# A change to a kernel

A Trainium2 kernel in raw Bass. Each change is traced through the code before it is run; then its result is given, and at the end why.

## The inputs

From the reference program:

~~~python
D_MODEL = 1024
BATCH = 1
SEQ = 256
DEPTH = 2
N_A = DEPTH // 2
N_B = DEPTH - N_A
CONV_W = 3
HEAD_DIM = 64
N_HEADS = D_MODEL // HEAD_DIM
N_KV_HEADS = 4
GROUP = N_HEADS // N_KV_HEADS
WINDOW = 128
BLOCK = 128
ROT_DIM = HEAD_DIM // 4
ROPE_THETA = 500000.0
D_FF = ((8 * D_MODEL // 3 + 255) // 256) * 256
EPS = 1e-6
NEG = -1e30
N_MIXERS = 2
DN_HEADS = 8
DN_HEAD_DIM = 128
DN_DIM = DN_HEADS * DN_HEAD_DIM
DN_CONV = 4
DN_CHUNK = 64
DN_IN = 4 * DN_DIM + 2 * DN_HEADS
MB_HEADS = 8
MB_HEAD_DIM = D_MODEL // MB_HEADS
MB_DIM = MB_HEADS * MB_HEAD_DIM
MB_BLOCK = 256
MB_TOPK = 3
MB_QCHUNK = 16
D_FF_2 = 4 * D_MODEL
RMS_EPS = 1e-6
N_DN_LAYERS = (DEPTH + 1) // 2
N_MB_LAYERS = DEPTH // 2
_drawn_inputs = setup_inputs
def setup_inputs(seed=0):
    out = dict(first_inputs(seed))
    for name, value in second_inputs(seed + 1).items():
        if name != "x":
            out[name + "_2"] = value
    return out
def setup_inputs(seed=0):
    import zlib
    import numpy as np
    out = dict(_drawn_inputs(seed))
    spreads = {}
    factors = {'b_sinks': 3.48,
     'mix_norm_g_2': 5.634,
     'mlp_norm_g_2': 11.23,
     'dn_out_norm_g_2': 8.0,
     'final_norm_g_2': 7.666}
    for name, (base, spread) in spreads.items():
        noise = np.random.default_rng([zlib.crc32(name.encode()), seed]).standard_normal(out[name].shape)
        drawn = base * np.exp(spread * noise) if base else spread * noise
        out[name] = __import__('jax').numpy.asarray(drawn.astype(out[name].dtype))
    for name, factor in factors.items():
        out[name] = (out[name] * factor).astype(out[name].dtype)
    return out
~~~

## The kernel

This version passes the check below. Parts that the changes do not touch are left out, as marked.

~~~python
from contextlib import ExitStack
import concourse.bass as bass
from concourse import mybir
ALU = mybir.AluOpType
ACT = mybir.ActivationFunctionType
F32 = mybir.dt.float32
F32R = mybir.dt.float32r
U8 = mybir.dt.uint8
X = mybir.AxisListType.X
P = 128
T = 256
NT = T // P
D = 1024
KC = D // P
FF = 2816
NF = FF // P
FF2 = 4096
NM = FF2 // P
# ... lines 19 to 24 left out
NHD = 8
SW_SCALE = HD ** -0.5
MB_SCALE = DH ** -0.5
RING = 6
RAW = 3
AHEAD = 4
BODY = RING
U_MIX = 0
U_MIXO = U_MIX + 3 * KC
U_FF = [U_MIXO + KC, 0]
U_KV = U_FF[0] + 3 * NF
U_Q = U_KV + 4
U_O = U_Q + KC
U_FF[1] = U_O + KC
U_DN = U_FF[1] + 3 * NF
U_DNO = U_DN + 4 * NHD
U_MLP = [U_DNO + KC, 0]
U_MB = U_MLP[0] + 2 * NM
U_MBV = U_MB + 2 * NHD
# ... lines 44 to 47 left out
G_A, G_F0, G_F1, G_KV, G_B, G_X0, G_X1, G_M0, G_M1 = [KC * n for n in range(9)]
G_CONV = 9 * KC
C_ID, C_INCL, C_STRICT, C_NEG, C_ONE = [P * n for n in range(5)]
# ... lines 51 to 56 left out
DN_STRAIGHT = 3 * BODY
W_SG, W_HX = 0, 3 * T
W_CSB, W_CU, W_Y = 6 * T, 8 * T, 10 * T
W_QTOK, W_QT, W_KDUP, W_KT, W_V, W_RT = 0, 2048, 4096, 5120, 6144, 6656
W_S, W_PT = 7168, 7168 + 3 * 768
W_MQK, W_MV = 0, 4096
W_QKV, W_Z, W_GRP = 0, 24 * T, 32 * T
# ... lines 64 to 72 stand in the diff
        CORE_BODY += [("pe", f"zT{_l - 1}"), ("dve", f"zT{_l - 1}_copy")]
    CORE_BODY += [("pe", f"d{_l}"), ("dve", f"x{_l}" if _l < LEVELS - 1 else "z_last")]
# ... lines 75 to 84 stand in the diff
    mine = [(s, k) for e, s, k in CORE_ORDER if e == engine]
    return mine.index((step, g)) + 1
def val(static, i, per):
    return static if i is None else i * per + static
def turns(eng, first, n, body, step):
    whole = n // body
    if whole > 1:
        with eng.Fori(0, whole) as i:
            for js in range(first, first + body):
                step(js, i)
        first, n = first + whole * body, n - whole * body
    for js in range(first, first + n):
        step(js, None)
def build(nc, a, out):
    ctx = ExitStack()
    with ctx:
        def sb(name, shape, dt=F32):
            return ctx.enter_context(nc.sbuf_tensor(name, shape, dt))
        def sem(name):
            return ctx.enter_context(nc.semaphore(name))
        w_raw = sb("w_raw", [P, RAW, 1024])
        w_hi = sb("w_hi", [P, RING, 1024], F32R)
        w_lo = sb("w_lo", [P, RING, 1024], F32R)
        h = sb("h", [P, NT, D])
        xh, xl = sb("xh", [P, KC, T], F32R), sb("xl", [P, KC, T], F32R)
        yh, yl = sb("yh", [P, KC, T], F32R), sb("yl", [P, KC, T], F32R)
# ... lines 111 to 117 stand in the diff
        lmask = sb("lmask", [P, 2 * LEVELS, P], U8)
        rows = work[0:96, W_CBUF:W_CBUF + 2 * P].rearrange("p (a n) -> p a n", a=2)
        wba = work[:, W_CBUF + 2 * P:W_CBUF + 3 * P].rearrange("p (k n) -> p k n", k=KC)
        gT = sb("gT", [P, 96])
        cT = sb("cT", [P, 96])
        og = sb("og", [P, 1])
        wba_split = sb("wba_split", [P, KC, 2, 16], F32R)
        sinks = sb("sinks", [P, NH])
        dtb, alog = sb("dtb", [P, NHD]), sb("alog", [P, NHD])
        sums = sb("sums", [P, 52])
        means = sb("means", [P, 52])
        rstd = sb("rstd", [P, 52])
# ... lines 130 to 139 left out
        qkss = sb("qkss", [P, 4, 16])
        pair = sb("pair", [P, 12, 16])
        oss = sb("oss", [P, 3, 16])
        acc = ctx.enter_context(nc.psum_tensor("acc", [P, 4, 512], F32))
        hp = ctx.enter_context(nc.psum_tensor("hp", [P, 4, 512], F32))
        ident = const[:, C_ID:C_ID + P]
        landed = [sem(f"landed{s}") for s in range(RAW)]
        hi_ready, lo_ready, unit_used = sem("hi_ready"), sem("lo_ready"), sem("unit_used")
        x_loaded, early_loaded, late_loaded, masks_loaded = (
            sem("x_loaded"), sem("early_loaded"), sem("late_loaded"), sem("masks_loaded"))
# ... lines 150 to 159 stand in the diff
            sem("c_copied"), sem("pad_zero"), sem("cu_step"), sem("y_ready"))
        act_done, hid_mul, hid_hi, hid_ready = (
            sem("act_done"), sem("hid_mul"), sem("hid_hi"), sem("hid_ready"))
        kv_copied, q_copied = sem("kv_copied"), sem("q_copied")
        rot_mul, rot_done, k_dup = sem("rot_mul"), sem("rot_done"), sem("k_dup")
        kT_ps, kT_copied, qT_ps, qT_copied = sem("kT_ps"), sem("kT_copied"), sem("qT_ps"), sem("qT_copied")
        sc_done, s_made, mx_done, nm_ready = sem("sc_done"), sem("s_made"), sem("mx_done"), sem("nm_ready")
        dsk_ready, p_ready, pt_ps, pt_ready = sem("dsk_ready"), sem("p_ready"), sem("pt_ps"), sem("pt_ready")
# ... lines 168 to 174 stand in the diff
            sem("conv_in"), sem("conv_first"), sem("conv_step"), sem("conv_silu"))
        z_ready, qk_sq, qk_ps = sem("z_ready"), sem("qk_sq"), sem("qk_ps")
        gc_ps = sem("gc_ps")
        core = {"pe": sem("core_tensor"), "act": sem("core_scalar"),
                "dve": sem("core_vector"), "pool": sem("core_pool")}
        def wk(at, n):
            return work[:, at:at + n]
        def small_psum(slot):
            return hp[:, slot, 0:T]
# ... lines 184 to 187 left out
        def core_buf(g, name):
# ... lines 189 to 194 left out
            at = W_GRP + ((g % 2) * 9 + where[name]) * 512
# ... lines 196 to 200 left out
        def out_psum(half, t):
            return (acc if half == 0 else hp)[:, t, :].rearrange("p (k n) -> p k n", k=4)
# ... lines 203 to 206 left out
        def per_pair(row, g):
            return pair[:, row, 4 * g:4 * g + 4].unsqueeze(2).broadcast_to([P, 4, P])
        def core_wait(eng, engine, step, g):
            eng.wait_ge(core[engine], core_value(engine, step, g))
        def wait_unit(eng, us, i=None):
# ... lines 212 to 220 stand in the diff
        @block.sync
        def _(sp_):
# ... lines 223 to 238 stand in the diff
                    .then_inc(late_loaded, 16)
                sp_.dma_start(sinks[:, :], a["b_sinks"].broadcast_to([P, NH])).then_inc(late_loaded, 16)
                sp_.dma_start(dtb[:, :], a["dn_dt_bias_2"].broadcast_to([P, NHD])).then_inc(late_loaded, 16)
                sp_.dma_start(alog[:, :], a["dn_a_log_2"].broadcast_to([P, NHD])).then_inc(late_loaded, 16)
            def load_gpost(p):
                vector = [a["a_post_norm"], a["ffn_post_norm"][0:1], a["b_post_norm"],
                          a["ffn_post_norm"][1:2], a["final_norm_g_2"].rearrange("(a d) -> a d", a=1)][p]
                if p >= 2:
                    sp_.wait_ge(h_new, 4 * (p - 2) + 4)
                sp_.dma_start(gpost[:, p % 2, :], vector.broadcast_to([P, D])).then_inc(gpost_loaded[p % 2], 16)
            def load(us, i, src, k):
                if us >= RAW or i is not None:
                    sp_.wait_ge(lo_ready, val(us - RAW + 1, i, BODY))
# ... lines 252 to 320 left out
            for t in range(NT):
                sp_.wait_ge(out_ready, t + 1)
                sp_.dma_start(out[0, t * P:(t + 1) * P, :], xn[:, t, :]).then_inc(stored, 16)
            sp_.wait_ge(stored, 16 * NT)
        @block.gpsimd
        def _(pool):
# ... lines 327 to 329 left out
            def pre(n, t):
# ... lines 331 to 337 left out
            def post(m, t):
                e = 2 * m + t
                c = 36 + 2 * e
                pool.wait_ge(post_sq, 2 * e + 2)
                nc.gpsimd.tensor_scalar(means[:, c:c + 1], sums[:, c:c + 1], sums[:, c + 1:c + 2], EPS,
                                        ALU.add, ALU.add).then_inc(post_mean, 1)
                pool.wait_ge(post_mean, e + 1)
                nc.gpsimd.tensor_tensor(rstd[:, c:c + 1], means[:, c:c + 1], half_neg[:, 0:1], ALU.pow) \
                    .then_inc(post_rstd, 1)
# ... lines 347 to 359 left out
            for e, step, g in CORE_ORDER:
# ... lines 361 to 365 left out
                    ins = nc.gpsimd.tensor_tensor(core_buf(g, "gs"), each(const[:, C_STRICT:C_STRICT + P]),
                                                  per_pair(3, g), ALU.mult)
                elif step == "decmask":
                    core_wait(pool, "act", "dec", g)
# ... lines 370 to 386 left out
        def _(act):
            def split(us, i=None):
                if us >= N_UNITS:
                    return
                act.wait_ge(landed[us % RAW], val(16 * (us // RAW + 1), i, 16 * BODY // RAW))
                if us >= RING or i is not None:
                    act.wait_ge(unit_used, val(us - RING + 1, i, BODY))
                nc.scalar.activation(w_hi[:, us % RING, :], w_raw[:, us % RAW, :], ACT.Copy).then_inc(hi_ready, 1)
            def splits(u0, n):
                for u in range(u0, u0 + n):
                    split(u + AHEAD)
            def pre_square(n, t):
                for half in range(2):
                    c = 4 * n + 2 * t + half
                    if n == 0:
                        act.wait_ge(x_loaded, 16)
                    else:
                        wait_h(act, n, t, half)
# ... lines 405 to 421 stand in the diff
                act.wait_ge(xf_ready, n_hi[0])
                nc.scalar.activation(hi[:, 4 * half:4 * half + 4, t * P:(t + 1) * P],
                                     xf[:, n_hi[0] % 2, :].rearrange("p (k n) -> p k n", k=4), ACT.Copy) \
                    .then_inc(xhi_ready, 1)
            def norm(n, post, his=None):
                his = his or [xh]
                if post:
                    for t in range(NT):
# ... lines 430 to 448 stand in the diff
                split(us + AHEAD, i)
                split(us + AHEAD + 1, i)
                wait_unit(act, us, i)
                if js >= 2 or i is not None:
                    act.wait_ge(y_ready, val(js - 1, i, 2))
                nc.scalar.activation(wk(W_CSB + (js % 2) * T, T), mix_psum(js, 0), ACT.Copy).then_inc(c_copied, 1)
                split(us + AHEAD + 2, i)
# ... lines 456 to 480 left out
            def relu2(layer):
                u0, cb = U_MLP[layer], 2 * NF + NM * layer
                def relu(js, i, unit):
                    wait_unit(act, unit, i)
                    act.wait_ge(hid_mul, val(cb + js - 2, i, 3))
# ... lines 486 to 500 left out
            def heads(first, n, scale, sink):
# ... lines 502 to 514 left out
                def pt_copy(k):
# ... lines 516 to 519 left out
                    nc.scalar.activation(pt_buf(i), hp[:, 0:2, 0:384], ACT.Copy).then_inc(pt_ready, 1)
# ... lines 521 to 525 left out
                for m in range(4):
                    half, t = m // 2, m % 2
                    act.wait_ge(oT_ps, (0 if sink else 4) + m + 1)
                    nc.scalar.activation(xh[:, 4 * half:4 * half + 4, t * P:(t + 1) * P], out_psum(half, t), ACT.Copy) \
                        .then_inc(oT_hi, 1)
            swiglu(0)
            norm(2, True, [xh, yh])
            splits(U_KV, 4)
            for t in range(NT):
                wait_unit(act, U_Q - 1)
                nc.scalar.activation(wk(W_KDUP + t * 512, 512).rearrange("p (g c n) -> p g c n", g=4, c=2)[:, :, 0, :],
                                     acc[:, 2 + t, 0:256].rearrange("p (g n) -> p g n", g=4), ACT.Copy)
                nc.scalar.activation(wk(W_V + t * 256, 256), acc[:, 2 + t, 256:512], ACT.Copy).then_inc(kv_copied, 1)
# ... lines 539 to 545 stand in the diff
                                     ACT.Copy).then_inc(q_copied, 1)
            for t in range(NT):
                act.wait_ge(kT_ps, t + 1)
                nc.scalar.activation(wk(W_KT, 1024).rearrange("p (g n) -> p g n", g=4)[:, :, t * P:(t + 1) * P],
                                     hp[:, 2 + t, :].rearrange("p (g n) -> p g n", g=4), ACT.Copy).then_inc(kT_copied, 1)
            for t in range(NT):
                for half in range(2):
                    act.wait_ge(qT_ps, 2 * t + half + 1)
                    nc.scalar.activation(
                        wk(W_QT + half * 1024, 1024).rearrange("p (g n) -> p g n", g=4)[:, :, t * P:(t + 1) * P],
                        hp[:, 2 * t + half, :].rearrange("p (g n) -> p g n", g=4), ACT.Copy).then_inc(qT_copied, 1)
# ... lines 557 to 569 left out
            def conv(js, i):
# ... lines 571 to 577 left out
                nc.scalar.activation(wk(c + 3, T), small_psum(js % 3), ACT.Copy).then_inc(conv_in, 1)
# ... lines 579 to 583 left out
            def silu(js, i):
                act.wait_ge(conv_step, val(3 * (js + 1), i, 3 * BODY))
                at = val(W_QKV + js * T, i, BODY * T)
# ... lines 587 to 593 left out
            for js in range(DN_STRAIGHT, 24):
                conv(js, None)
                if js - DN_STRAIGHT < 4:
                    part = js - DN_STRAIGHT
# ... lines 598 to 610 left out
            for e, step, g in CORE_ORDER:
# ... lines 612 to 615 left out
                if step == "dec":
                    core_wait(act, "pe", "decay", g)
                    if g >= 2:
                        core_wait(act, "pe", "oT", g - 2)
                    ins = nc.scalar.activation(buf("decI"), bank(2), ACT.Exp)
                elif step == "knT_copy":
                    core_wait(act, "pe", "knT", g)
                    if g >= 2:
                        core_wait(act, "dve", "yl", g - 2)
# ... lines 625 to 628 left out
                elif step == "x_copy":
                    core_wait(act, "pe", "xT", g)
                    core_wait(act, "dve", "kd", g)
# ... lines 632 to 654 left out
            def qk_copy(js, i):
                split(U_MB + js + AHEAD, i)
                wait_unit(act, U_MB + js, i)
                nc.scalar.activation(work[:, bass.ds(val(W_MQK + js * T, i, BODY * T), T)], small_psum(js % 3),
                                     ACT.Copy).then_inc(mb_copied, 1)
            turns(act, 0, 16, BODY, qk_copy)
# ... lines 661 to 667 stand in the diff
                                     ACT.Copy).then_inc(mbv_copied, 1)
            heads(NH // 2, NHD // 2, MB_SCALE, False)
            splits(U_MBO, KC)
            norm(7, False)
            relu2(1)
# ... lines 673 to 675 left out
        def _(dve):
            def split(us, i=None):
                if us >= N_UNITS:
                    return
                dve.wait_ge(hi_ready, val(us + 1, i, BODY))
                nc.vector.tensor_tensor(w_lo[:, us % RING, :], w_raw[:, us % RAW, :],
                                        w_hi[:, us % RING, :].bitcast(F32), ALU.subtract).then_inc(lo_ready, 1)
# ... lines 683 to 686 left out
            def pre(n, gains):
                for gain, hi, lo in gains:
                    for t in range(NT):
                        for half in range(2):
                            n_f = n_hi[0] + half + 1
                            dve.wait_ge(xT_ps, 4 * n + 2 * t + half + 1)
                            if n_f > 2:
                                dve.wait_ge(xT_ready, n_f - 2)
                            nc.vector.tensor_tensor(
# ... lines 696 to 698 left out
                                ALU.mult).then_inc(xf_ready, 1)
                        for half in range(2):
                            n_hi[0] += 1
                            at = (slice(None), slice(4 * half, 4 * half + 4), slice(t * P, (t + 1) * P))
                            dve.wait_ge(xhi_ready, n_hi[0])
                            nc.vector.tensor_tensor(
                                lo[at], xf[:, n_hi[0] % 2, :].rearrange("p (k n) -> p k n", k=4),
                                hi[at].bitcast(F32), ALU.subtract).then_inc(xT_ready, 1)
            def post(m):
                dve.wait_ge(gpost_loaded[m % 2], 16 * (m // 2 + 1))
                for t in range(NT):
                    e = 2 * m + t
                    for half in range(2):
                        cols = slice(512 * half, 512 * half + 512)
                        dve.wait_ge(post_sq, 2 * e + half + 1)
                        nc.vector.tensor_tensor(xn[:, t, cols], acc[:, 2 * t + half, :], gpost[:, m % 2, cols],
                                                ALU.mult).then_inc(post_tmp, 1)
                    dve.wait_ge(post_tmp, 2 * e + 2)
                    dve.wait_ge(post_rstd, e + 1)
                    for half in range(2):
                        at = (slice(None), t, slice(512 * half, 512 * half + 512))
                        nc.vector.scalar_tensor_tensor(out=h[at], in0=xn[at], scalar=rstd[:, 36 + 2 * e:37 + 2 * e],
# ... lines 721 to 728 stand in the diff
            nc.vector.tensor_copy(gT[:, :], acc[:, 0, 0:96])
            nc.vector.tensor_copy(cT[:, :], acc[:, 1, 0:96]).then_inc(gains_ready, 1)
# ... lines 731 to 738 stand in the diff
                for n in range(3):
                    split(us + AHEAD + n, i)
                cu = wk(W_CU, T + 2)
                y = wk(W_Y + (js % 2) * T, T)
                def tap(w):
                    return gT[:, bass.ds(val(G_CONV + w * KC + js, i, 2), 1)]
# ... lines 745 to 766 left out
            def hidden(js, i, cb, ring, up_bank, unit):
# ... lines 768 to 771 left out
                nc.vector.tensor_tensor(hx, hp[:, up_bank, 0:T], sg, ALU.mult).then_inc(hid_mul, 1)
# ... lines 773 to 777 left out
            def swiglu(layer):
                u0, cb = U_FF[layer], NF * layer
# ... lines 780 to 792 left out
            def relu2(layer):
                u0, cb = U_MLP[layer], 2 * NF + NM * layer
# ... lines 795 to 821 left out
            def heads(first, n, sink):
                def scores(k):
# ... lines 824 to 829 left out
                    ps = acc[:, 2 * (i % 2):2 * (i % 2) + 2, 0:384]
# ... lines 831 to 878 left out
            def out_T(hi, lo, s):
                for n in range(4):
                    half, t = n // 2, n % 2
                    at = (slice(None), slice(4 * half, 4 * half + 4), slice(t * P, (t + 1) * P))
# ... lines 883 to 897 left out
            for t in range(NT):
                dve.wait_ge(kv_copied, t + 1)
                kd = wk(W_KDUP + t * 512, 512).rearrange("p (g c n) -> p g c n", g=4, c=2)
                rotary(t, kd[:, :, 0, :], t, NKV)
                dve.wait_ge(rot_done, 2 * (t + 1))
                nc.vector.tensor_copy(kd[:, :, 1, :], kd[:, :, 0, :]).then_inc(k_dup, 1)
# ... lines 904 to 939 left out
            th = lambda v: v.rearrange("p (h t) -> p h t", t=2)
# ... lines 941 to 982 left out
            for e, step, g in CORE_ORDER:
# ... lines 984 to 987 left out
                if step == "kscale":
                    core_wait(dve, "pe", "kvT", g)
# ... lines 990 to 993 left out
                elif step == "kd":
                    core_wait(dve, "dve", "kscale", g)
                    ins = nc.vector.tensor_tensor(buf("kd"), buf("kn"), per_pair(5, g), ALU.mult)
                elif step == "attn":
                    core_wait(dve, "pe", "scores", g)
# ... lines 999 to 1004 stand in the diff
                    core_wait(dve, "dve", "b", g)
                    ins = nc.vector.copy_predicated(buf("Z"), level(0, 1), buf("B"))
                elif step[0] == "x":
                    n = int(step[1:])
                    core_wait(dve, "pe", f"d{n}", g)
# ... lines 1010 to 1042 left out
                elif step == "y":
                    core_wait(dve, "pe", "oT", g)
# ... lines 1045 to 1051 left out
                else:
                    core_wait(dve, "dve", "yh", g)
# ... lines 1054 to 1079 left out
        def _(pe):
            mm = nc.tensor.matmul
            def take(us, i=None):
                pe.wait_ge(lo_ready, val(us + 1, i, BODY))
            def feature_chunk(us, i, ps, hi, lo):
                take(us, i)
                wh = w_hi[:, us % RING, :].rearrange("p (k n) -> p k n", k=KC)
                wl = w_lo[:, us % RING, :].rearrange("p (k n) -> p k n", k=KC)
                for k in range(KC):
                    mm(ps, wh[:, k, :], hi[:, k, :], start=(k == 0), stop=False)
                    mm(ps, wh[:, k, :], lo[:, k, :], start=False, stop=False)
# ... lines 1091 to 1129 stand in the diff
            def pre(n, sets=1):
# ... lines 1131 to 1159 stand in the diff
            pe.wait_ge(gains_ready, 1)
            pre(0)
            def mixer(js, i):
                us = U_MIX + 3 * js
                if js >= 2 or i is not None:
# ... lines 1165 to 1167 left out
                for kind in range(2 if js == 0 and i is None else 0, 3):
                    feature_chunk(us + kind, i, mix_psum(js, kind), xh, xl)
            for js in range(2):
                mixer(js, None)
            turns(pe, 2, KC - 2, 2, mixer)
            project_out(U_MIXO, yh, yl, y_ready, lambda k: max(k + 1, KC - 1))
            pre(1)
            def down(us, i, js, cb, ring, first=False):
                pe.wait_ge(hid_ready, val(cb + js + 1, i, ring))
# ... lines 1177 to 1183 stand in the diff
                    for n in range(2):
                        feature_chunk(us + n, i, hp[:, 2 * (js % 2) + n, 0:T], xh, xl)
                def step(js, i):
                    us = u0 + 2 + 3 * js
                    gate_up(us, i, js + 1)
                    down(us + 2, i, js, cb, 2, first=(js == 0))
                first_pair(u0, [hp[:, n, 0:T] for n in range(2)])
# ... lines 1191 to 1194 left out
            def relu2(layer):
                u0, cb = U_MLP[layer], 2 * NF + NM * layer
# ... lines 1197 to 1206 left out
            def heads(first, n, sink):
# ... lines 1208 to 1214 left out
                def scores(k):
# ... lines 1216 to 1218 left out
                    if not sink and k < NT:
                        pe.wait_ge(mbv_copied, k + 1)
                    for hd in range(2):
                        q, key = qk(2 * k + hd)
                        ps = acc[:, 2 * (i % 2) + hd, :]
# ... lines 1224 to 1258 left out
                for k in range(n + 3):
# ... lines 1260 to 1267 left out
                    if k == n + 1:
                        pe.wait_ge(s_made, first + n)
                        turn_out(0, first + n // 2)
                u0, base = (U_O, 0) if sink else (U_MBO, 4)
                for k in range(KC - 3):
                    pe.wait_ge(oT_ready, base + (2 if k < 4 else 4))
# ... lines 1274 to 1280 stand in the diff
                us = U_KV + n
                take(us)
                pe.wait_ge(xT_ready, pre.ready - 5 + n // 2)
                for kk in range(2):
                    k, cols = 2 * n + kk, slice(512 * kk, 512 * kk + 512)
                    for t in range(NT):
                        rows_ = slice(t * P, (t + 1) * P)
                        mm(acc[:, 2 + t, :], xh[:, k, rows_], w_hi[:, us % RING, cols], start=(k == 0), stop=False)
                        mm(acc[:, 2 + t, :], xh[:, k, rows_], w_lo[:, us % RING, cols], start=False, stop=False)
                        ins = mm(acc[:, 2 + t, :], xl[:, k, rows_], w_hi[:, us % RING, cols], start=False, stop=(k == KC - 1))
                ins.then_inc(unit_used, 1)
            take(U_Q)
            pe.wait_ge(xT_ready, pre.ready - 1)
            row_tile(U_Q, 0, yh[:, 0, :], yl[:, 0, :], True, False)
            pe.wait_ge(kv_copied, NT)
            row_tile(U_Q, 1, yh[:, 0, :], yl[:, 0, :], True, False).then_inc(unit_used, 1)
# ... lines 1297 to 1303 stand in the diff
                    at = W_KDUP + t * 512 + g * P
                    ins = nc.tensor.transpose(hp[:, 2 + t, g * P:(g + 1) * P], wk(at, P), ident)
                ins.then_inc(kT_ps, 1)
            for t in range(NT):
                pe.wait_ge(rot_done, 2 * (2 + t + 1))
                if t == 1:
                    pe.wait_ge(kT_copied, NT)
                for half in range(2):
                    for k in range(4):
                        at = W_QTOK + t * D + (4 * half + k) * P
# ... lines 1314 to 1320 left out
            def gate_inputs(t):
                pe.wait_ge(wba_step, 2)
                pe.wait_ge(xT_ready, pre.ready)
                ps = acc[:, 0, 32 * t:32 * t + 32]
# ... lines 1325 to 1335 left out
            def row_sums(part):
                pe.wait_ge(qk_sq, part + 1)
# ... lines 1338 to 1363 left out
            for e, step, g in CORE_ORDER:
# ... lines 1365 to 1378 left out
                elif step == "decay":
                    core_wait(pe, "pool", "gs", g)
# ... lines 1381 to 1384 left out
                    for p in pairs:
                        ins = mm(bank(2)[:, p, :], buf("gs")[:, p, :], const[:, C_INCL:C_INCL + P], start=True, stop=True)
                elif step == "knT":
                    core_wait(pe, "dve", "kscale", g)
                    for p in pairs:
                        nc.tensor.transpose(bank(0)[:, p, :], buf("kn")[:, p, :], ident)
                    for p in pairs:
# ... lines 1392 to 1397 stand in the diff
                        mm(bank(2)[:, p, :], buf("knT")[:, p, :], qT(p), start=True, stop=True)
                        ins = mm(bank(3)[:, p, :], buf("knT")[:, p, :], buf("kbT")[:, p, :], start=True, stop=True)
                elif step == "xT":
                    core_wait(pe, "dve", "z0", g)
                    for p in pairs:
                        ins = nc.tensor.transpose(bank(0)[:, p, :], buf("Z")[:, p, :], ident)
                elif step[0] == "y":
                    n = int(step[1:])
                    if n == 1:
                        core_wait(pe, "act", "x_copy", g)
# ... lines 1408 to 1452 left out
                else:
                    if g == 2:
                        core_wait(pe, "dve", "yl", 1)
                        for k in range(4):
                            take(U_DNO + k)
                            row_tile(U_DNO + k, 0, yh[:, k, :], yl[:, k, :], k == 0, False)
                    core_wait(pe, "dve", "on", g)
                    for p in pairs:
                        ins = nc.tensor.transpose(bank(3)[:, p, :], buf("o")[:, p, :], ident)
                ins.then_inc(core["pe"], 1)
            core_wait(pe, "dve", "yl", 2)
            for k in range(4):
# ... lines 1465 to 1471 stand in the diff
            def mb_chunk(js, i):
                if js >= 3 or i is not None:
                    pe.wait_ge(mb_copied, val(js - 2, i, BODY))
                feature_chunk(U_MB + js, i, small_psum(js % 3), xh, xl)
            first_pair(U_MB, [small_psum(0), small_psum(1)])
            mb_chunk(2, None)
# ... lines 1478 to 1484 stand in the diff
            relu2(1)
_INS = ["x", "a_pre_norm", "a_w_in", "a_conv_w", "a_w_out", "a_post_norm", "ffn_pre_norm", "ffn_w_gate_up",
        "ffn_w_down", "ffn_post_norm", "kv_norm", "w_kv", "b_pre_norm", "b_w_q", "b_sinks", "b_w_o", "b_post_norm",
        "mix_norm_g_2", "mlp_norm_g_2", "dn_w_in_2", "dn_conv_w_2", "dn_a_log_2", "dn_dt_bias_2",
        "dn_out_norm_g_2", "dn_w_out_2", "mb_w_in_2", "mb_w_out_2", "mlp_w_up_2", "mlp_w_down_2", "final_norm_g_2"]
# ... lines 1490 to 1531 left out
~~~

## The check

Each version is built for the chip and then run in the instruction-level simulator with its race detector on. The run must end, and the outputs must be finite and agree with the reference within bounds. A version can fail by a data race, a semaphore race, a deadlock, NaN or inf, wrong values, a read of memory that it has not written, or a refusal by the build. The simulator fills memory that was never written with NaN and refuses most reads of bytes that still belong to an earlier tile.

## Change 1, to the kernel above

~~~diff
--- before.py
+++ after.py
@@ -64,9 +64,9 @@
 W_SQ, W_CBUF, W_YBUF = W_GRP, W_GRP + 16 * T, W_GRP + 16 * T + 3 * 260
 N_WORK = W_GRP + 2 * 9 * 512
 W_JUNK = N_WORK - 4 * D
-CORE_HEAD = [("pool", "gs"), ("pe", "kvT"), ("pe", "decay"), ("dve", "kscale"), ("dve", "kd")]
-CORE_BODY = [("act", "dec"), ("pool", "decmask"), ("pe", "knT"), ("act", "knT_copy"), ("act", "z_init"),
-             ("pe", "scores"), ("dve", "attn"), ("dve", "b"), ("dve", "z0"), ("pe", "xT"), ("act", "x_copy")]
+CORE_HEAD = [("pool", "gs"), ("pe", "kvT"), ("pe", "decay"), ("dve", "kscale"), ("pe", "knT")]
+CORE_BODY = [("dve", "kd"), ("act", "dec"), ("pool", "decmask"), ("act", "knT_copy"), ("act", "z_init"),
+             ("pe", "scores"), ("dve", "b"), ("dve", "z0"), ("dve", "attn"), ("pe", "xT"), ("act", "x_copy")]
 for _l in range(1, LEVELS):
     CORE_BODY += [("pe", f"y{_l}"), ("act", f"y{_l}_copy")]
     if 1 < _l:
@@ -75,10 +75,12 @@
 CORE_BODY += [("pe", "vn0"), ("act", "vn0_copy"), ("pe", "state"), ("act", "state_copy"), ("pe", "o0"),
               ("pe", "kqs"), ("dve", "rhs1"), ("dve", "t1"), ("pe", "vn1"), ("act", "vn1_copy"), ("pe", "o1")]
 CORE_OUT = [("dve", "o"), ("act", "osq"), ("pool", "omean"), ("pool", "orstd")]
-CORE_TAIL = [("dve", "on"), ("pe", "oT"), ("dve", "y"), ("dve", "yh"), ("dve", "yl")]
+CORE_NORM = [("dve", "on"), ("pe", "oT")]
+CORE_TAIL = [("dve", "y"), ("dve", "yh"), ("dve", "yl")]
 CORE_ORDER = [(e, s, g) for steps, groups in (
     (CORE_HEAD, (0, 1)), (CORE_BODY, (0, 1)), (CORE_HEAD[:1], (2, 3)), (CORE_OUT, (0, 1)),
-    (CORE_HEAD[1:], (2, 3)), (CORE_TAIL, (0, 1)), (CORE_BODY, (2, 3)), (CORE_OUT, (2, 3)), (CORE_TAIL, (2, 3)))
+    (CORE_HEAD[1:], (2, 3)), (CORE_NORM + CORE_TAIL, (0, 1)), (CORE_BODY, (2, 3)), (CORE_OUT, (2, 3)),
+    (CORE_NORM, (2, 3)), (CORE_TAIL, (2,)), (CORE_TAIL, (3,)))
               for e, s in steps for g in groups]
 BA_IN, BA_G, BA_SUMS = 4, 8, 9
 def core_value(engine, step, g):
@@ -111,7 +113,6 @@
         xn = sb("xn", [P, NT, D])
         xf = sb("xf", [P, 2, 512])
         gpost = sb("gpost", [P, 2, D])
-        diag = sb("diag", [P, NT, P])
         hh, hl = sb("hh", [P, 3, T], F32R), sb("hl", [P, 3, T], F32R)
         work = sb("work", [P, N_WORK])
         const = sb("const", [P, N_CONST])
@@ -150,10 +151,10 @@
         gpost_loaded = [sem(f"gpost_loaded{s}") for s in range(2)]
         rows_T, gains_ready, pool_const = sem("rows_T"), sem("gains_ready"), sem("pool_const")
         pre_sq, pre_mean, pre_rstd = sem("pre_sq"), sem("pre_mean"), sem("pre_rstd")
-        diag_ready, xT_ps, xf_ready, xhi_ready, xT_ready = (
-            sem("diag_ready"), sem("xT_ps"), sem("xf_ready"), sem("xhi_ready"), sem("xT_ready"))
-        acc_first, post_sq, post_mean, post_rstd = (
-            sem("acc_first"), sem("post_sq"), sem("post_mean"), sem("post_rstd"))
+        xn_ready, xT_ps, xf_ready, xhi_ready, xT_ready = (
+            sem("xn_ready"), sem("xT_ps"), sem("xf_ready"), sem("xhi_ready"), sem("xT_ready"))
+        acc_part, post_sq, post_mean, post_rstd = (
+            sem("acc_part"), sem("post_sq"), sem("post_mean"), sem("post_rstd"))
         post_tmp, h_new, out_ready, stored = (
             sem("post_tmp"), sem("h_new"), sem("out_ready"), sem("stored"))
         c_copied, pad_zero, cu_step, y_ready = (
@@ -168,7 +169,7 @@
         pv_done, den_ready, rinv_ready, o_made = (
             sem("pv_done"), sem("den_ready"), sem("rinv_ready"), sem("o_made"))
         oT_ps, oT_hi, oT_ready = sem("oT_ps"), sem("oT_hi"), sem("oT_ready")
-        mb_copied, mbv_copied, qv_first = sem("mb_copied"), sem("mbv_copied"), sem("qv_first")
+        mb_copied, mbv_copied, qv_part = sem("mb_copied"), sem("mbv_copied"), sem("qv_part")
         wba_step, ba_ps, ba_step, ba_act, ba_pool = (
             sem("wba_step"), sem("ba_ps"), sem("ba_step"), sem("ba_act"), sem("ba_pool"))
         conv_in, conv_first, conv_step, conv_silu = (
@@ -212,9 +213,10 @@
             eng.wait_ge(unit_used, val(us + 1, i, BODY))
         def wait_h(eng, n, t, half):
             eng.wait_ge(h_new, 4 * (n - 1) + 2 * t + half + 1)
-        def wait_acc(eng, m, t):
-            if t == 0:
-                eng.wait_ge(acc_first, m + 1)
+        def wait_acc(eng, m, t, half):
+            q = 2 * t + half
+            if q < 3:
+                eng.wait_ge(acc_part, 3 * m + q + 1)
             else:
                 wait_unit(eng, LAST_UNIT[m])
         block = ctx.enter_context(nc.Block())
@@ -223,16 +225,6 @@
             x_t = a["x"].rearrange("b (t p) d -> p (b t) d", p=P)
             sp_.dma_start(h[:, :, :], x_t).then_inc(x_loaded, 16)
             sp_.dma_start(const[:, :], a["consts"]).then_inc(early_loaded, 16)
-            def rows_in(at, k, vector):
-                sp_.dma_start(rows[at:at + k, 0, :], vector).then_inc(early_loaded, 16)
-            for at, name, l in ((G_A, "a_pre_norm", 0), (G_F0, "ffn_pre_norm", 0), (G_F1, "ffn_pre_norm", 1),
-                                (G_B, "b_pre_norm", 0), (G_X0, "mix_norm_g_2", 0), (G_X1, "mix_norm_g_2", 1),
-                                (G_M0, "mlp_norm_g_2", 0), (G_M1, "mlp_norm_g_2", 1)):
-                rows_in(at, KC, a[name][l].rearrange("(k p) -> k p", p=P))
-            rows_in(G_KV, KC, a["kv_norm"].rearrange("(k p) -> k p", p=P))
-            rows_in(G_CONV, 3 * KC, a["a_conv_w"].rearrange("a w (k p) -> (a w k) p", p=P))
-            sp_.dma_start(rows[:, 1, :], a["dn_conv_w_2"].rearrange("a w (k p) -> (a w k) p", p=P)) \
-                .then_inc(early_loaded, 16)
             def late_loads():
                 sp_.dma_start(og[:, :], a["dn_out_norm_g_2"].rearrange("a d -> d a")).then_inc(late_loaded, 16)
                 sp_.dma_start(wba, a["dn_w_in_2"][0].rearrange("(k p) n -> p k n", p=P)[:, :, 4 * D:4 * D + 16]) \
@@ -405,17 +397,17 @@
                     nc.scalar.activation(wk(W_JUNK + 1024 * t + 512 * half, 512), h[:, t, 512 * half:512 * half + 512],
                                          ACT.Square, scale=D ** -0.5, accum_out=sums[:, c:c + 1]).then_inc(pre_sq, 1)
             def post_square(m, t):
-                wait_acc(act, m, t)
                 for half in range(2):
+                    wait_acc(act, m, t, half)
                     c = 36 + 4 * m + 2 * t + half
                     nc.scalar.activation(wk(W_JUNK + (2 + t) * D + 512 * half, 512), acc[:, 2 * t + half, :],
                                          ACT.Square, scale=D ** -0.5, accum_out=sums[:, c:c + 1]).then_inc(post_sq, 1)
-            def pre_diag(n, t):
-                if n == 0:
-                    act.wait_ge(early_loaded, 16 * 12)
+            def pre_scale(n, t):
                 act.wait_ge(pre_rstd, 2 * n + t + 1)
-                nc.scalar.activation(diag[:, t, :], ident, ACT.Copy, scale=rstd[:, 4 * n + 2 * t:4 * n + 2 * t + 1]) \
-                    .then_inc(diag_ready, 1)
+                for half in range(2):
+                    cols = slice(512 * half, 512 * half + 512)
+                    nc.scalar.activation(xn[:, t, cols], h[:, t, cols], ACT.Copy,
+                                         scale=rstd[:, 4 * n + 2 * t:4 * n + 2 * t + 1]).then_inc(xn_ready, 1)
             n_hi = [0]
             def pre_hi(hi, t, half):
                 n_hi[0] += 1
@@ -430,19 +422,33 @@
                         post_square(n - 1, t)
                 pre_square(n, 0)
                 if n:
-                    pre_diag(n, 0)
+                    pre_scale(n, 0)
                 pre_square(n, 1)
                 if not n:
-                    pre_diag(n, 0)
+                    pre_scale(n, 0)
+                    pre_scale(n, 1)
+                    split(0)
+                    split(1)
                 pre_hi(his[0], 0, 0)
-                pre_diag(n, 1)
+                if n:
+                    pre_scale(n, 1)
                 for r, hi in enumerate(his):
                     for t in range(NT):
                         for half in range(2):
                             if r or t or half:
                                 pre_hi(hi, t, half)
+            def rows_in(at, k, vector):
+                act.dma_start(rows[at:at + k, 0, :], vector).then_inc(early_loaded, 16)
+            for at, name, l in ((G_A, "a_pre_norm", 0), (G_F0, "ffn_pre_norm", 0), (G_F1, "ffn_pre_norm", 1),
+                                (G_B, "b_pre_norm", 0), (G_X0, "mix_norm_g_2", 0), (G_X1, "mix_norm_g_2", 1),
+                                (G_M0, "mlp_norm_g_2", 0), (G_M1, "mlp_norm_g_2", 1)):
+                rows_in(at, KC, a[name][l].rearrange("(k p) -> k p", p=P))
+            rows_in(G_KV, KC, a["kv_norm"].rearrange("(k p) -> k p", p=P))
+            rows_in(G_CONV, 3 * KC, a["a_conv_w"].rearrange("a w (k p) -> (a w k) p", p=P))
+            act.dma_start(rows[:, 1, :], a["dn_conv_w_2"].rearrange("a w (k p) -> (a w k) p", p=P)) \
+                .then_inc(early_loaded, 16)
             norm(0, False)
-            for u in range(AHEAD):
+            for u in range(2, AHEAD):
                 split(u)
             def mixer(js, i):
                 us = U_MIX + 3 * js
@@ -539,7 +545,7 @@
             splits(U_Q, KC)
             for t in range(NT):
                 if t == 0:
-                    act.wait_ge(qv_first, 1)
+                    act.wait_ge(qv_part, 2)
                 else:
                     wait_unit(act, U_O - 1)
                 nc.scalar.activation(wk(W_QTOK + t * D, D).rearrange("p (a n) -> p a n", a=2), acc[:, 2 * t:2 * t + 2, :],
@@ -661,7 +667,7 @@
             splits(U_MBV, KC)
             for t in range(NT):
                 if t == 0:
-                    act.wait_ge(qv_first, 2)
+                    act.wait_ge(qv_part, 3 + 2)
                 else:
                     wait_unit(act, U_MBO - 1)
                 nc.scalar.activation(wk(W_MV + t * D, D).rearrange("p (a n) -> p a n", a=2), acc[:, 2 * t:2 * t + 2, :],
@@ -721,8 +727,8 @@
                                                        in1=h[at], op0=ALU.mult, op1=ALU.add).then_inc(h_new, 1)
             def residual(m):
                 for t in range(NT):
-                    wait_acc(dve, m, t)
                     for half in range(2):
+                        wait_acc(dve, m, t, half)
                         at = (slice(None), t, slice(512 * half, 512 * half + 512))
                         nc.vector.tensor_tensor(h[at], acc[:, 2 * t + half, :], h[at], ALU.add).then_inc(h_new, 1)
             dve.wait_ge(rows_T, 1)
@@ -731,8 +737,10 @@
             dve.wait_ge(gains_ready, 1)
             nc.vector.memset(wk(W_CU, 2), 0.0).then_inc(pad_zero, 1)
             dve.wait_ge(pad_zero, 1)
+            split(0)
+            split(1)
             pre(0, [(G_A, xh, xl)])
-            for u in range(AHEAD):
+            for u in range(2, AHEAD):
                 split(u)
             def mixer(js, i):
                 us = U_MIX + 3 * js
@@ -999,6 +1007,8 @@
                     core_wait(dve, "pool", "decmask", g)
                     ins = nc.vector.tensor_tensor(buf("attnT"), bank(2), buf("decI"), ALU.mult)
                 elif step == "b":
+                    core_wait(dve, "pe", "scores", g)
+                    core_wait(dve, "pool", "decmask", g)
                     ins = nc.vector.tensor_tensor(buf("B"), bank(3), buf("decS"), ALU.mult)
                 elif step == "z0":
                     core_wait(dve, "act", "z_init", g)
@@ -1091,39 +1101,41 @@
                     ins = mm(ps, wl[:, k, :], hi[:, k, :], start=False, stop=(k == KC - 1))
                 ins.then_inc(unit_used, 1)
                 return ins
+            def row_bank(us, t, half, hi, lo, first, last):
+                cols = slice(512 * half, 512 * half + 512)
+                wh, wl = w_hi[:, us % RING, cols], w_lo[:, us % RING, cols]
+                th, tl = hi[:, t * P:(t + 1) * P], lo[:, t * P:(t + 1) * P]
+                ps = acc[:, 2 * t + half, :]
+                mm(ps, th, wh, start=first, stop=False)
+                mm(ps, th, wl, start=False, stop=False)
+                return mm(ps, tl, wh, start=False, stop=last)
             def row_tile(us, t, hi, lo, first, last):
-                wh, wl = w_hi[:, us % RING, :], w_lo[:, us % RING, :]
-                th, tl = hi[:, t * P:(t + 1) * P], lo[:, t * P:(t + 1) * P]
-                for half in range(2):
-                    cols = slice(512 * half, 512 * half + 512)
-                    ps = acc[:, 2 * t + half, :]
-                    mm(ps, th, wh[:, cols], start=first, stop=False)
-                    mm(ps, th, wl[:, cols], start=False, stop=False)
-                    ins = mm(ps, tl, wh[:, cols], start=False, stop=last)
-                return ins
+                row_bank(us, t, 0, hi, lo, first, last)
+                return row_bank(us, t, 1, hi, lo, first, last)
             def row_unit(us, i, hi, lo, first, last):
                 take(us, i)
                 for t in range(NT):
                     ins = row_tile(us, t, hi, lo, first, last)
                 ins.then_inc(unit_used, 1)
-            def finish(us, operands, waits, first_done):
-                for t in range(NT):
+            def finish(us, operands, waits, part_done):
+                for q in range(4):
+                    t, half = q // 2, q % 2
                     for n, (hi, lo) in enumerate(operands):
-                        if t == 0:
+                        if q == 0:
                             take(us + n)
                             if waits:
                                 pe.wait_ge(hid_ready, waits[n])
-                        ins = row_tile(us + n, t, hi, lo, False, n == len(operands) - 1)
-                        if t == 1:
+                        ins = row_bank(us + n, t, half, hi, lo, False, n == len(operands) - 1)
+                        if q == 3:
                             ins.then_inc(unit_used, 1)
-                    if t == 0:
-                        ins.then_inc(first_done, 1)
+                    if q < 3:
+                        ins.then_inc(part_done, 1)
             def project_out(u0, hi, lo, sem_, value):
                 for k in range(KC - 3):
                     pe.wait_ge(sem_, value(k))
                     row_unit(u0 + k, None, hi[:, k, :], lo[:, k, :], k == 0, False)
                 pe.wait_ge(sem_, value(KC - 1))
-                finish(u0 + KC - 3, [(hi[:, k, :], lo[:, k, :]) for k in range(KC - 3, KC)], None, acc_first)
+                finish(u0 + KC - 3, [(hi[:, k, :], lo[:, k, :]) for k in range(KC - 3, KC)], None, acc_part)
             def stay_busy(n):
                 for _ in range(n):
                     mm(hp[:, 3, :], ident, const[:, 0:512], start=True, stop=True)
@@ -1131,29 +1143,31 @@
                 if n:
                     stay_busy(3)
                 for t in range(NT):
-                    pe.wait_ge(diag_ready, 2 * n + t + 1)
                     for half in range(2):
+                        pe.wait_ge(xn_ready, 4 * n + 2 * t + half + 1)
                         for k in range(4):
                             c = (4 * half + k) * P
-                            ins = mm(hp[:, 2 * t + half, k * P:(k + 1) * P], h[:, t, c:c + P], diag[:, t, :],
-                                     start=True, stop=True)
+                            ins = nc.tensor.transpose(hp[:, 2 * t + half, k * P:(k + 1) * P], xn[:, t, c:c + P], ident)
                         ins.then_inc(xT_ps, 1)
                 pre.ready += 4 * sets
             pre.ready = 0
             def first_pair(us, banks):
                 for half in range(2):
-                    pe.wait_ge(xT_ready, pre.ready - 1 + half)
-                    for n, ps in enumerate(banks):
-                        if half == 0:
-                            take(us + n)
-                        wh = w_hi[:, (us + n) % RING, :].rearrange("p (k n) -> p k n", k=KC)
-                        wl = w_lo[:, (us + n) % RING, :].rearrange("p (k n) -> p k n", k=KC)
-                        for k in range(4 * half, 4 * half + 4):
-                            mm(ps, wh[:, k, :], xh[:, k, :], start=(k == 0), stop=False)
-                            mm(ps, wh[:, k, :], xl[:, k, :], start=False, stop=False)
-                            ins = mm(ps, wl[:, k, :], xh[:, k, :], start=False, stop=(k == KC - 1))
-                        if half == 1:
-                            ins.then_inc(unit_used, 1)
+                    for part in range(2):
+                        pe.wait_ge((xhi_ready, xT_ready)[part], pre.ready - 1 + half)
+                        for n, ps in enumerate(banks):
+                            if half == 0 and part == 0:
+                                take(us + n)
+                            wh = w_hi[:, (us + n) % RING, :].rearrange("p (k n) -> p k n", k=KC)
+                            wl = w_lo[:, (us + n) % RING, :].rearrange("p (k n) -> p k n", k=KC)
+                            for k in range(4 * half, 4 * half + 4):
+                                if part == 0:
+                                    mm(ps, wh[:, k, :], xh[:, k, :], start=(k == 0), stop=False)
+                                    mm(ps, wl[:, k, :], xh[:, k, :], start=False, stop=False)
+                                else:
+                                    ins = mm(ps, wh[:, k, :], xl[:, k, :], start=False, stop=(k == KC - 1))
+                            if half == 1 and part == 1:
+                                ins.then_inc(unit_used, 1)
             pe.wait_ge(early_loaded, 16 * 12)
             nc.tensor.transpose(acc[:, 0, 0:96], rows[:, 0, :], const[0:96, C_ID:C_ID + 96])
             nc.tensor.transpose(acc[:, 1, 0:96], rows[:, 1, :], const[0:96, C_ID:C_ID + 96]).then_inc(rows_T, 1)
@@ -1177,7 +1191,7 @@
                 row_unit(us, i, hh[:, js % ring, :], hl[:, js % ring, :], first, False)
             def last_downs(us, js, cb, ring):
                 finish(us, [(hh[:, (js + n) % ring, :], hl[:, (js + n) % ring, :]) for n in range(2)],
-                       [cb + js + 1, cb + js + 2], acc_first)
+                       [cb + js + 1, cb + js + 2], acc_part)
             def swiglu(layer):
                 u0, cb = U_FF[layer], NF * layer
                 def gate_up(us, i, js):
@@ -1274,7 +1288,7 @@
                     row_unit(u0 + k, None, xh[:, k, :], xl[:, k, :], k == 0, False)
                     if k == 0:
                         turn_out(1, first + n)
-                finish(u0 + KC - 3, [(xh[:, k, :], xl[:, k, :]) for k in range(KC - 3, KC)], None, acc_first)
+                finish(u0 + KC - 3, [(xh[:, k, :], xl[:, k, :]) for k in range(KC - 3, KC)], None, acc_part)
             swiglu(0)
             pre(2, 2)
             for n in range(4):
@@ -1297,7 +1311,7 @@
             for k in range(1, KC - 3):
                 pe.wait_ge(xT_ready, pre.ready - 1 + k // 4)
                 row_unit(U_Q + k, None, yh[:, k, :], yl[:, k, :], False, False)
-            finish(U_Q + KC - 3, [(yh[:, k, :], yl[:, k, :]) for k in range(KC - 3, KC)], None, qv_first)
+            finish(U_Q + KC - 3, [(yh[:, k, :], yl[:, k, :]) for k in range(KC - 3, KC)], None, qv_part)
             for t in range(NT):
                 pe.wait_ge(k_dup, t + 2)
                 for g in range(NKV):
@@ -1392,6 +1406,7 @@
                         ins = nc.tensor.transpose(bank(1)[:, p, :], buf("kb")[:, p, :], ident)
                 elif step == "scores":
                     core_wait(pe, "act", "knT_copy", g)
+                    core_wait(pe, "act", "dec", g)
                     if g >= 2:
                         core_wait(pe, "dve", "y", g - 2)
                     for p in pairs:
@@ -1465,7 +1480,7 @@
                 row_tile(U_DNO + k, 1, yh[:, k, :], yl[:, k, :], k == 0, False).then_inc(unit_used, 1)
             row_unit(U_DNO + 4, None, yh[:, 4, :], yl[:, 4, :], False, False)
             core_wait(pe, "dve", "yl", 3)
-            finish(U_DNO + 5, [(yh[:, k, :], yl[:, k, :]) for k in range(5, KC)], None, acc_first)
+            finish(U_DNO + 5, [(yh[:, k, :], yl[:, k, :]) for k in range(5, KC)], None, acc_part)
             pre(5)
             relu2(0)
             pre(6)
@@ -1478,7 +1493,7 @@
             turns(pe, 3, 2 * NHD - 3, BODY, mb_chunk)
             for k in range(KC - 3):
                 row_unit(U_MBV + k, None, xh[:, k, :], xl[:, k, :], k == 0, False)
-            finish(U_MBV + KC - 3, [(xh[:, k, :], xl[:, k, :]) for k in range(KC - 3, KC)], None, qv_first)
+            finish(U_MBV + KC - 3, [(xh[:, k, :], xl[:, k, :]) for k in range(KC - 3, KC)], None, qv_part)
             pe.wait_ge(mb_copied, 2 * NHD)
             heads(NH // 2, NHD // 2, False)
             pre(7)
~~~

### Trace

1. The diff, in order.
 - `CORE_*` tables: `knT` joins the head, `kd` moves to the body, `attn` moves behind `z0`, and the tail is split for groups 2 and 3.
 - `diag` goes; `diag_ready`, `acc_first` and `qv_first` give way to `xn_ready`, `acc_part` and `qv_part`.
 - `wait_acc` takes `half`.
 - Eleven row DMAs move from SP to ACT.
 - `post_square` and `residual` wait per bank.
 - `pre_diag` becomes `pre_scale`, writing `xn`; `pre` now transposes `xn`.
 - ACT and DVE make splits 0 and 1 earlier.
 - `b` and `scores` gain waits.
 - `row_tile` is built from `row_bank`; `finish` goes bank by bank; `first_pair` is cut in two parts.

2. Row DMAs. `rows_in` runs 8 + 1 + 1 = 10 times, `rows[:, 1, :]` is the 11th and `const` on SP the 12th, so `pe.wait_ge(early_loaded, 16 * 12)` is the full sum and the mixing of queues cannot satisfy it early. `rows` starts at W_CBUF = 8192 + 4096 = 12288 and spans 256 columns; `W_JUNK` = 17408 - 4096 = 13312, so the first squares do not touch it. The removed ACT wait on `early_loaded` protected the read of `ident`; that read is now on the PE, after its own wait. Closed.

3. `xn` as the norm's buffer. Does `pre_scale` overwrite data still in use? It waits `pre_rstd` at 2n+t+1, which follows both halves of `pre_square(n, t)`, each after `wait_h` (after `x_loaded` for n=0). In `post`, `h_new` is incremented by the very instruction that reads `xn[at]`, so that read has ended. `h` is stable too: its next writer needs accumulators that the PE makes after the transposes. In the other direction, DVE `post` writes `xn` after having waited `xT_ps` for the same norm, and after `post_sq` of a later matmul. Attention scratch, if it lies in `xn`, is read by the PE before the `finish` of the projection that leads to `h_new`. Closed on the printed lines.

4. Counts. ACT increments `xn_ready` in order t, half: for n=0 values 1..4, for n=3 values 13..16. The PE waits `4 * n + 2 * t + half + 1`, the same values. The transposes are fp32 in, fp32 PSUM out, like the kernel's `kT` ones. PE transpose output goes to PSUM, as the Trainium skill says it must. All four per bank write disjoint 128 columns and accumulate nothing.

5. Can the new ACT order hang? For n=0: squares 0 and 1, scales 0 and 1, splits 0 and 1, then `pre_hi`. Splits 0 and 1 need `landed[0]`, `landed[1]`; loads below RAW=3 have no slot wait. DVE split 0 waits `hi_ready` 1, which ACT supplies without needing `xf`. Then `range(2, AHEAD)` supplies 2 and 3, so numbering stays 0,1,2,3 on both engines. For n>0, `pre_hi(0, 0)` needs only t=0's transposes, and `pre_scale(n, 0)` precedes it. No cycle.

6. `finish`. For q=0..3, t=q//2, half=q%2; three units each add into bank q, with `take` at q=0 and `unit_used` at q=3 for each unit, in order. `part_done` rises on q=0,1,2. For m=0 readers wait 1,2,3 then LAST_UNIT; for m=7 they wait 22,23,24. The eight finishes on `acc_part` are the mixer, swiglu 0, attention, swiglu 1, delta-net, relu2 0, block attention and relu2 1. `qv_part` 2 means banks 0 and 1 of the Q finish; 3 + 2 = 5 means the same of the `U_MBV` finish. A reader of bank 0 beside PE writes to bank 1 is in another bank, which the Trainium skill's PSUM page allows. ACT and DVE do not meet on one bank, since `post` waits `post_sq` for that half.

7. `first_pair`. Part 0 waits `xhi_ready` at `pre.ready - 1 + half`; both counters rise once per (set, t, half), so ready-1 is t=1, half=0: all of chunks 0..3 of `xh`. Part 0 uses wh·xh and wl·xh, part 1 adds wh·xl after `xT_ready`. `start` falls on k=0 of part 0 and `stop` on k=7 of part 1. Are the banks free? `xhi_ready` for t=1, half=0 implies DVE has read hp banks 0, 1, 2; the pairs shown use hp banks 0 and 1. Bank 3 could still be being read, but the next chunks follow the full `xT_ready`. The banks named in relu2 and the mixer are left out.

8. Core head. For g=2 the PE now does `knT` before `oT` of g=0. It waits `kscale` 2, which DVE issues after `o` of groups 0 and 1, so with `o` complete the bank 0 and 1 users of g=0 up to `o1` are finished. `oT` and `y` are tied to bank 3, and `scores` still waits `y` of g-2. `knT` writes only PSUM; the SBUF copy `knT_copy` keeps its wait on `yl` of g-2. `kd` reads `kn`; `x_copy` keeps `core_wait(act, "dve", "kd", g)`. The queues have no cycle: kd 2 follows yl 1, which needs oT 1, which needs on 1.

9. `b` and `attn` swapped. `b` used to inherit attn's waits; it now states `scores` and `decmask` itself. `scores` waits `dec` before overwriting bank 2. Does anything rely on `z0` implying `attn`? `xT` writes bank 0 only, but then `y1` follows `x_copy`, and `attn` still reads bank 2 and decI. If `y1` or `d1` writes bank 2, or a copy lands in decI's slot, nothing printed orders it with `attn`. Those banks and slots are in left-out lines, so this stays open. From `x1` on, DVE order covers attnT's readers.

10. Split tail. `yl` 2 now no longer follows `y` 3. After it the PE writes acc banks 2 and 3 for t=1. `out_psum`-like halves suggest even groups in acc and odd ones in hp; the `bank` line is left out. Chunks 0..3 come from groups 0 and 1, chunk 4 from group 2, and the final part waits `yl` 3. Data needs are met.

11. Weighing. No printed line yields a certain fault: counts, accumulation flags and the reuse of `xn` all close. The riskiest new access is the late `attn` read of bank 2 beside `y1`/`d1`; a data race is the failure to expect if one exists. For the printed accesses, the riskiest is `xn` being rewritten, closed by `h_new` on the reading instruction. The forecast is a pass, with that reservation.

Verdict before the run: it passes the check (chance of passing: 64 in 100).

### Result

The version passed the check.

## Why change 1 passed

A near version failed with a data race:

~~~text
RaceCondition: Single-core race (core 0)
READ(work) without proper synchronization with prior op WRITE(work) which is Pool instruction #48, but this READ is only synchronized with Pool instructions through #45.
Prior Instruction I-781 :  PL TensorTensor wait:S[core_scalar]>=1 out=[dt.float32@work_set+11264:[[17408, 128], [1, 512]]] in=[dt.float32@xn_set+512:[[2048, 128], [1, 512]], dt.float32@const_set+384:[[1316, 128], [0, 4], [1, 128]]] op=AluOpType.mult 
[cut]
~~~

From that version to this one:

~~~diff
--- before.py
+++ after.py
@@ -1008,4 +1008,6 @@
                     ins = nc.vector.tensor_tensor(buf("attnT"), bank(2), buf("decI"), ALU.mult)
                 elif step == "b":
+                    core_wait(dve, "pe", "scores", g)
+                    core_wait(dve, "pool", "decmask", g)
                     ins = nc.vector.tensor_tensor(buf("B"), bank(3), buf("decS"), ALU.mult)
                 elif step == "z0":
~~~

The change puts `("dve", "b"), ("dve", "z0"), ("dve", "attn")` where `attn` used to come first. `b` reads `bank(3)` and `buf("decS")`. In the old kernel it had no waits of its own: the two waits of `attn`, just ahead on the same queue, covered both reads. With `b` first, the most fragile point is its own start, and `core_wait(dve, "pe", "scores", g)` and `core_wait(dve, "pool", "decmask", g)` now stand inside that branch.

The near version differs only in lacking those two lines. Its message names Pool #48, waiting `S[core_scalar]>=1`, the value of `dec` for group 0. It writes `work` at 11264 = `W_GRP` 8192 + 6 × 512, a slot of group 0, multiplying by `const` at 384, which is `C_NEG`. The reader had seen Pool only through #45. The message is cut before the reader; it is likely `b` reading `decS` for group 0. The missing `scores` wait would have exposed `bank(3)` as well; no run shows that alone.

The rule comes from the code and the message: a read on another engine needs a wait that reaches its writer. The added wait in `scores` on `dec` raises no bound: on `core["act"]`, `dec` of group 0 is 1 and `knT_copy` of group 0 is 3.

On a chip. No chip run of this version is shown, and a pass in the simulator leaves that open.

The trace in hindsight. Step 9 decided it: it saw that `b` used to inherit the waits of `attn` and now states `scores` and `decmask` itself. Step 6 is wrong in one detail: it has three units add into each bank in `finish`, but `last_downs` passes two operands, so the swiglu and relu2 finishes have two units; the counts of `acc_part` are the same either way. The doubt in step 9, whether `y1`, `d1` or a copy meets the late `attn` read of bank 2 or `decI`, is settled by the pass in the simulator only; the bank and slot lines are left out. Step 10 guessed that odd groups lie in `hp`; the run reports no race there, without proving the layout. Step 3 left scratch in `xn` as a condition; the message shows an operand of the Pool multiply at `xn_set+512`. Step 8 took the completion of `o` as covering `o1`, on a wait that is left out.

To carry over. When two instructions on one engine swap places, list the waits that the later one got from the earlier one's position, and check that each one it still needs is stated in its own branch or just ahead on the same queue, for every buffer and PSUM bank it reads or writes.
